# A change to a kernel

A Trainium2 kernel in raw Bass. Each change is traced through the code before it is run; then its result is given, and at the end why.

## The inputs

From the reference program:

~~~python
D_MODEL = 1024
BATCH = 1
SEQ = 512
DEPTH = 1
ATT_PATTERNS = ((128, 1), (512, 4), (2048, 16))
ATT_GROUPS = len(ATT_PATTERNS)
ATT_HEADS = 8
ATT_HEAD_DIM = 64
ATT_WIDTH = ATT_HEADS * ATT_HEAD_DIM
ATT_BLOCK = 128
RWKV_WIDTH = D_MODEL
RWKV_HEAD_DIM = 64
RWKV_HEADS = RWKV_WIDTH // RWKV_HEAD_DIM
DECAY_LORA = 64
AAA_LORA = 64
GATE_LORA = 160
D_FF = 2816
CONV_WIDTH = 3
N_BRANCHES = 2
ATT_IN = ATT_GROUPS * 3 * ATT_WIDTH
RWKV_IN = 3 * RWKV_WIDTH + DECAY_LORA + AAA_LORA + GATE_LORA
GATE_IN = N_BRANCHES * D_MODEL
N_IN = ATT_IN + RWKV_IN + GATE_IN
RMS_EPS = 1e-6
GN_EPS = 64e-5
CHUNK = 64
Q_BLOCK = 128
MLA_HEADS = 8
MLA_NOPE = 64
MLA_ROPE = 32
MLA_QK = MLA_NOPE + MLA_ROPE
MLA_V = 64
Q_LORA = 256
KV_LORA = 128
ROPE_BASE = 10000.0
CA_HEADS = 8
CA_HEAD_DIM = 64
LEFT_CHUNKS = 8
BAND = (LEFT_CHUNKS + 1) * CHUNK
MAX_REL = 256
MLA_WIDTH = MLA_HEADS * MLA_V
CA_WIDTH = CA_HEADS * CA_HEAD_DIM
N_GROUPS = 4
EXPERTS_PER_GROUP = 8
TOP_K = 2
EXPERT_FF = 256
def setup_inputs(seed=0):
    out = dict(first_inputs(seed))
    for name, value in second_inputs(seed + 1).items():
        if name != "x":
            out[name + "_2"] = value
    return out
def setup_inputs(seed=0):
    import zlib
    import numpy as np
    out = dict(_drawn_inputs(seed))
    spreads = {}
    factors = {'norm1_w': 2.967,
     'b_gate': 4.536,
     'w2': 7.34,
     'a0': 4.233,
     'k_k': 4.53,
     'k_a': 3.9,
     'lnx_w': 4.505,
     'lnx_b': 7.19,
     'conv_b': 3.769,
     'g_mix_2': 4.79,
     'g_q_2': 8.0,
     'g_kv_2': 8.0,
     'b_rg_2': 18.691,
     'b_re_2': 17.972,
     'g_final_2': 7.793,
     'g_ffn_2': 5.404}
    for name, (base, spread) in spreads.items():
        noise = np.random.default_rng([zlib.crc32(name.encode()), seed]).standard_normal(out[name].shape)
        drawn = base * np.exp(spread * noise) if base else spread * noise
        out[name] = __import__('jax').numpy.asarray(drawn.astype(out[name].dtype))
    for name, factor in factors.items():
        out[name] = (out[name] * factor).astype(out[name].dtype)
    return out
~~~

## The kernel

This version passes the check below. Parts that the changes do not touch are left out, as marked.

~~~python
from contextlib import ExitStack
import numpy as np
# ... lines 3 to 8 stand in the diff
AX = mybir.AxisListType
P = 128
T = 512
D = 1024
KT = D // P
R = 4
SLOT = 2048
EPS = 1e-6
GN_EPS = 64e-5
KAPPA = float(np.exp(-0.5))
C = 64
NCH = T // C
# ... lines 21 to 33 left out
def shape_constants():
    p = np.arange(P)[:, None]
    parts = []
    at = {}
    def add(name, a):
        at[name] = (sum(x.shape[1] for x in parts), a.shape[1])
# ... lines 40 to 66 left out
    return np.concatenate(parts, axis=1), at
CONSTS, CONST_AT = shape_constants()
NCONST = CONSTS.shape[1]
PHASES = [("ada1", 24), ("lora", 2), ("rkv", 12), ("rw_out", 8), ("qk", 12), ("v", 6), ("at_out", 8), ("w_o", 4),
          ("up", 22), ("down", 12), ("ada2", 24), ("in2", 9), ("lat2", 14), ("mla_out", 8), ("band_out", 8),
          ("w_out2", 4), ("moe", 96)]
FIRST, _n = {}, 0
for _name, _k in PHASES:
    FIRST[_name] = _n
# ... lines 76 to 79 left out
for _b in LEVELS:
    PRODUCTS += [(f"y{_b}", "AD")] + ([(f"x{_b}", "D")] if _b != LEVELS[-1] else []) + [(f"xT{_b}", "D")]
PRODUCTS += [("w1", "AD"), ("sav", "AD"), ("z", "AD"), ("r", "D"), ("y0", "AD"), ("g", "D"), ("h", "AD")]
PNAMES = [n for n, _ in PRODUCTS]
PER_QUAD = {e: 2 * sum(e in who for _, who in PRODUCTS) for e in "AD"}
def emptied(quad, product, sub, engine):
    i = PNAMES.index(product)
    n = 2 * sum(engine in who for _, who in PRODUCTS[:i])
# ... lines 88 to 92 left out
class Link:
    def __init__(self, eng, sem):
        self.eng, self.sem, self.n, self.off = eng, sem, 0, 0
    def __call__(self, ins):
        ins.then_inc(self.sem, 1)
        self.n += 1
        return self.n + self.off
    def done(self, ins):
# ... lines 101 to 107 stand in the diff
        ring = sb("ring", [P, R, SLOT])
        const = sb("const", [P, CONST_AT["near"][0]])
        cols = sb("cols", [P, NCOL])
        mod = sb("mod", [P, 48])[:, :]
        small = sb("small", [P, 160])
        hT = sb("hT", [P, KT, T])[:, :, :]
        arena = sb("arena", [P, 37888])
        ps = ctx.enter_context(nc.psum_tensor("ps", [P, 8, 512], F32))
        def area(at, *dims):
            n = int(np.prod(dims))
            v = arena[:, at:at + n]
# ... lines 119 to 130 left out
        x_in = area(20480, KT, T)
# ... lines 132 to 141 left out
        merged = area(30720, KT, T)
        gate = area(28416, 2, T)
        QK = area(0, 24, T)
        VT = area(12288, 4, 1536)
        masks = area(18432, 1792)
        near, every4, every16 = masks[:, 0:256], masks[:, 256:768], masks[:, 768:1280]
        xT = area(0, KT, T)
# ... lines 149 to 154 stand in the diff
        VA = area(14848, 4, T)
        QB, KB, VB = area(16896, 4, T), area(18944, 4, T), area(20992, 4, T)
        BT = area(23040, 8, T)
        CH = area(27136, T)
        COS, SIN = area(27648, T), area(28160, T)
        PROB2 = ([area(28672 + i * T, T) for i in range(2)], [area(at, T) for at in (29696, 36352)],
                 [area(30208 + i * T, T) for i in range(2)])
# ... lines 162 to 166 left out
        merged2, gate2 = area(6656, KT, T), area(4096, 2, T)
# ... lines 168 to 172 left out
        WR, BRT = area(12288, KT, 36), area(12576, 36)
# ... lines 174 to 179 left out
        SEL, F1, F2 = [area(15136 + 128 * i_, 4, 32) for i_ in range(3)]
# ... lines 181 to 183 left out
        WGT, ROW0, RANK2, RANK_IN, WGT_IN = [area(15804 + 8 * i_, 8) for i_ in range(5)]
# ... lines 185 to 188 left out
        OMU, OKA, GAIN = small[:, 20:47], small[:, 48:56], small[:, 56:64]
# ... lines 190 to 192 left out
        full = [sem(f"full{i}") for i in range(R)]
        half_done = sem("half_done")
        freed = {"A": sem("freed_by_act"), "D": sem("freed_by_dve")}
        act_link, dve_link, pool_link = sem("act_link"), sem("dve_link"), sem("pool_link")
        got_const, got_x, got_lora, got_g2, got_masks, got_x1 = [sem(n) for n in (
            "got_const", "got_x", "got_lora", "got_g2", "got_masks", "got_x1")]
        squared, summed, rooted, normed = sem("squared"), sem("summed"), sem("rooted"), sem("normed")
        mod_ready, row_copied, mod_turned = sem("mod_ready"), sem("row_copied"), sem("mod_turned")
        scaled = sem("scaled")
        lora_ready = sem("lora_ready")
        made = sem("made")
        emptA, emptD = sem("emptied_by_act"), sem("emptied_by_dve")
        chan, cum, decay, maskp = sem("chan_ready"), sem("cum_ready"), sem("decay_ready"), sem("masked_by_pool")
        stepped, state_ready = sem("stepped"), sem("state_ready")
        y_made, mean_made, var_made, g_made = sem("y_made"), sem("mean_made"), sem("var_made"), sem("g_made")
        y_added, centred, y_sq, y_root, y_final = [sem(n) for n in (
            "y_added", "centred", "y_squared", "y_rooted", "y_final")]
        gate_ready = sem("gate_ready")
# ... lines 211 to 216 stand in the diff
        lat_sq, lat_sum, lat_root, lat_ready = [sem("latent_" + n) for n in ("squared", "summed", "rooted", "ready")]
        angled, rotated, band_ready = sem("angled"), sem("sines"), sem("band_ready")
        routed, route_exp, h2_made, h2_ready, selected, ranked, counted, rounds_ready, indexed = [sem(n) for n in (
            "logits_made", "route_exp", "h2_made", "h2_ready", "selected", "ranked", "counted", "rounds_ready", "indexed")]
        gu_done, down_made, placed, gathered, xe_ready, silu_m, mhid = [sem(n) for n in (
            "gate_up_done", "down_made", "placed", "gathered", "tokens_ready", "moe_silu", "moe_hidden")]
        copied = {"A": sem("result_by_act"), "D": sem("result_by_dve")}
        y_stored = [sem("results_stored_even"), sem("results_stored_odd")]
        fetched = [sem(f"fetched{i}") for i in range(4)]
        mixed, mix_turned, round_link, half_mixed, round_held = [sem(n) for n in ("mixed", "mix_turned", "round_link", "half_mixed", "round_held")]
        tail_link, out_scaled = sem("tail_link"), sem("out_scaled")
        stored = sem("stored")
        HALVES = {"ada1": (0, 1), "lora": (0, 3), "rkv": (0, 24), "rw_out": (8, 8), "qk": (12, 12), "v": (6, 6),
                  "at_out": (8, 8), "w_o": (0, 8), "up": (0, 44), "down": (0, 8),
                  "ada2": (0, 1), "in2": (9, 8), "lat2": (14, 14), "mla_out": (8, 8), "band_out": (8, 8),
                  "w_out2": (0, 8), "moe": (0, 8)}
        BEFORE, na, nd = {}, 0, 0
        for ph, _k in PHASES:
# ... lines 235 to 240 stand in the diff
                    pe.wait_ge(freed[e], BEFORE[phase][e])
        def bc(v, n):
            return v.unsqueeze(2).broadcast_to([v.shape[0], v.shape[1], n])
        def rep(v, n):
            return v.unsqueeze(1).broadcast_to([v.shape[0], n, v.shape[1]])
        def chunks(v):
            return v.rearrange("p (c k) -> p c k", k=C)
# ... lines 248 to 278 left out
        for parts_, us_ in ((parts1, units), (parts_mla, units), (parts_band, units)):
            for i_, u_ in enumerate(us_):
                TURNED.append((TURNED[-1] if TURNED else 0) + -(-parts_(u_, i_)["tiles"] // 4))
        block = ctx.enter_context(nc.Block())
        @block.sync
        def _(sp):
# ... lines 285 to 288 left out
            def load(src, parts=P):
                m = n[0]
                n[0] += 1
                if m >= R:
                    sp.wait_ge(half_done, 2 * (m - R) + 2)
                size = src.shape[1] * src.shape[2]
                dst = ring[0:parts, m % R, 0:size].rearrange("p (k c) -> p k c", c=src.shape[2])
                sp.dma_start(dst, src).then_inc(full[m % R], 16)
            def wcols(w, c0, nc_=256):
                return w.rearrange("(k p) c -> p k c", p=P)[:, :, c0:c0 + nc_]
            def stream(w, count, at=0, step=256):
                first = n[0]
                wv = w.rearrange("(k p) c -> p k c", p=P)
                with sp.Fori(0, count // R) as i:
                    for j in range(R):
                        m = first + j
                        sp.wait_ge(half_done, i * (2 * R) + (2 * (m - R) + 2))
                        sp.dma_start(ring[:, m % R, :].rearrange("p (k c) -> p k c", c=256),
                                     wv[:, :, bass.ds(i * (R * 256) + (at + j * 256), 256)]).then_inc(full[m % R], 16)
# ... lines 308 to 313 left out
            stream(a["w_ada"], 20, at=4 * 256)
# ... lines 315 to 335 left out
            for g in range(3):
# ... lines 337 to 339 left out
                if g == 0:
                    sp.wait_ge(half_done, 2 * FIRST["qk"])
# ... lines 342 to 350 left out
            for g in range(4):
                load(wcols(a["w_o"], g * 256))
                if g == 0:
                    sp.wait_ge(scored, len(units))
                    sp.dma_start(xT, xv).then_inc(got_x1, 16)
            upv = a["w_up"].rearrange("(k p) (g c) -> p g k c", p=P, g=2)
            first = n[0]
            def up_load(m, j):
                for g in range(2):
                    dst = ring[:, m % R, :].rearrange("p (g k c) -> p g k c", g=2, c=P)[:, g]
                    sp.dma_start(dst, upv[:, g, :, j]).then_inc(full[m % R], 8 * 2)
            with sp.Fori(0, 5) as i:
                for j in range(R):
                    m = first + j
                    sp.wait_ge(half_done, i * (2 * R) + (2 * (m - R) + 2))
                    up_load(m, bass.ds(i * (R * P) + j * P, P))
            for j in range(20, 22):
                m = first + j
                sp.wait_ge(half_done, 2 * (m - R) + 2)
# ... lines 370 to 389 left out
            for w, at in ((a["w_oa_2"], 1952), (a["w_ob_2"], 1952 + D)):
                for g in range(4):
                    load(wcols(a["w_in_2"], at + g * 256))
# ... lines 393 to 400 left out
            first = n[0]
            sp.wait_ge(half_done, 2 * first)
            sp.wait_ge(rounds_ready, 1)
            rounds = sp.value_load(NRD[0:1, 0:1].bitcast(I32), min_val=1, max_val=T // SLOTS)
            with sp.Fori(0, rounds) as r:
                with sp.Fori(0, 8) as i:
                    for j in range(4):
                        step = r * 32 + i * 4 + j
                        for part, w, c_ in ((0, gv, 256), (1, uv, 256), (2, wd, D)):
                            m = first + 3 * j + part
                            sp.wait_ge(*((down_made, step + 1), (gu_done, step * 2 + 1), (gu_done, step * 2 + 2))[part])
                            sp.dma_start(ring[:, m % R, :].rearrange("p (k c) -> p k c", c=c_),
                                         w[:, bass.ds(i * 4 + j, 1)].rearrange("p e k c -> p (e k) c")).then_inc(full[m % R], 16)
            sp.wait_ge(out_scaled, KT)
            sp.dma_start(a["out"].rearrange("(k p) t -> p k t", p=P), hT).then_inc(stored, 16)
            sp.wait_ge(stored, 16)
# ... lines 417 to 426 stand in the diff
                pe.wait_ge(full[m % R], full_value(m))
                return m
            def half(m, hf, bank, rhs, width=P, kts=KT, out=None, start=True, stop=True, inc=1, cols_=256, slot_=None):
                w = ring[:, m % R, 0:kts * cols_].rearrange("p (k c) -> p k c", c=cols_)
                dst = ps[0:width, bank, :] if out is None else out
                for k in range(kts):
                    mm = pe.matmul(dst, w[:, k, hf * P:hf * P + width], rhs(k),
                                   start=(start and k == 0), stop=(stop and k == kts - 1))
                mm.then_inc(half_done, inc)
# ... lines 436 to 440 left out
            def norm_sum(k_norm):
                pe.wait_ge(squared, k_norm + 1)
                for k in range(KT):
                    mm = pe.matmul(ps[:, 6, :], ones, hT[:, k, :], start=(k == 0), stop=(k == KT - 1))
                mm.then_inc(summed, 1)
            def ada(block_no, cvec):
                def turn(at, j):
                    for hf in range(2):
                        o = ps[:, 7, at + hf:at + hf + 1] if isinstance(at, int) else ps[:, 7, bass.ds(at + hf, 1)]
                        mm = pe.matmul(o, MROW[0:1, j % 4, hf * P:hf * P + P], ones[0:1, 0:1], start=True, stop=True)
                    return mm
                def one_slot(i, s_):
                    m = first + s_
                    pe.wait_ge(full[m % R], i * 16 + full_value(m))
                    pe.wait_ge(row_copied, i * 4 + (24 * block_no + s_ + 1))
                    w = ring[:, m % R, :].rearrange("p (k c) -> p k c", c=256)
                    for k in range(KT):
                        mm = pe.matmul(ps[0:1, s_ % 4, 0:256], cvec(k), w[:, k, :], start=(k == 0), stop=(k == KT - 1))
                    mm.then_inc(half_done, 2)
                    if s_ >= 2:
                        turn(i * 8 + 2 * (s_ - 2), s_ - 2)
                first = n[0]
                one_slot(0, 0)
                one_slot(0, 1)
                with pe.Fori(0, 3) as i:
# ... lines 466 to 468 left out
                with pe.Fori(0, 2) as i:
# ... lines 470 to 478 left out
            def h_(k):
                return hT[:, k, :]
            if stop < 1:
                return
            pe.wait_ge(normed, 1)
            drain_psum(pe, "lora")
            m = slot()
            half(m, 0, 0, h_)
            half(m, 1, 1, h_)
            m = slot()
            half(m, 0, 2, h_, width=32, cols_=32, inc=2)
# ... lines 490 to 520 left out
            for q in range(4):
# ... lines 522 to 529 left out
                def projected(m, hf, i):
                    hh = q * 6 + i
                    if hh >= 4:
                        pe.wait_ge(freed["D"], BEFORE["rkv"]["D"] + hh - 3)
# ... lines 534 to 549 left out
                pe.wait_ge(freed["D"], BEFORE["rkv"]["D"] + 6 * q + 6)
# ... lines 551 to 646 left out
            def gated_projection(phase, rhs, kts):
                drain_psum(pe, phase)
                for g in range(4):
                    m = slot()
                    for hf in range(2):
                        i = 2 * g + hf
                        if i >= 2:
                            pe.wait_ge(freed["A"], BEFORE[phase]["A"] + i - 1)
                        half(m, hf, i % 2, h_)
                    m = slot()
                    for hf in range(2):
                        i = 2 * g + hf
                        if i >= 2:
                            pe.wait_ge(freed["D"], BEFORE[phase]["D"] + i - 1)
# ... lines 661 to 664 left out
            def alternate(phase, hh):
                if hh >= 4:
                    e = "AD"[hh % 2]
                    pe.wait_ge(freed[e], BEFORE[phase][e] + (hh - 4) // 2 + 1)
# ... lines 669 to 674 left out
            def token_major(phase, count):
                drain_psum(pe, phase)
                for t in range(count):
                    m = slot()
                    w = ring[:, m % R, :].rearrange("p (k c) -> p k c", c=256)
                    for hf in range(2):
                        hh = 2 * t + hf
                        alternate(phase, hh)
                        for tt in range(2):
                            tok = (2 * hf + tt) * P
                            for k in range(KT):
                                mm = pe.matmul(ps[:, hh % 4, tt * 256:tt * 256 + 256], hT[:, k, tok:tok + P],
                                               w[:, k, :], start=(k == 0), stop=(k == KT - 1))
                        mm.then_inc(half_done, 1)
            token_major("v", 6)
            drain_psum(pe, "at_out")
            def attend(u0, us, parts_of, s_banks):
                def scores(i):
# ... lines 693 to 695 left out
                    for q_, ks, bk, n_ in parts_of(us[i], i)["scores"]:
                        for t_, (l, x) in enumerate(ks):
# ... lines 698 to 712 left out
                def weigh(i):
# ... lines 714 to 718 left out
                    for t_, v in enumerate(vs):
# ... lines 720 to 749 left out
            for t in range(4):
                m = slot()
                for hf in range(2):
                    hh = 2 * t + hf
                    if hh >= 4:
                        pe.wait_ge(freed["D"], BEFORE["w_o"]["D"] + hh - 3)
                    half(m, hf, hh % 4, lambda k: merged[:, k, :])
            norm_sum(1)
            pe.wait_ge(normed, 2)
# ... lines 759 to 779 stand in the diff
            for mm_ in range(4):
                for part, kts in enumerate((8, 8, 6)):
                    m = slot()
                    for hf in range(2):
                        hh = 2 * mm_ + hf
                        if hh >= 4 and part == 0:
                            pe.wait_ge(freed["D"], BEFORE["down"]["D"] + hh - 3)
                        half(m, hf, hh % 4, lambda k, part=part: hid[:, part * 8 + k, :], kts=kts,
# ... lines 788 to 794 left out
            pe.wait_ge(normed, 4)
            drain_psum(pe, "in2")
            o = 0
            for t in range(7):
                m = slot()
                for hf in range(1 if t == 2 else 2):
                    alternate("in2", o)
                    half(m, hf, o % 4, h_, cols_=P if t == 2 else 256, inc=2 if t == 2 else 1)
                    o += 1
            def token_slots(phase, o, count, src, kts):
                for t in range(count):
                    m = slot()
                    w = ring[:, m % R, 0:kts * 256].rearrange("p (k c) -> p k c", c=256)
                    for hf in range(2):
# ... lines 809 to 814 left out
                        mm.then_inc(half_done, 1)
                        o += 1
            token_slots("in2", o, 2, h_, KT)
# ... lines 818 to 830 left out
            for t in range(4):
                m = slot()
                for hf in range(2):
                    alternate("lat2", o)
                    w = ring[:, m % R, 0:P]
                    pe.matmul(ps[0:64, o % 4, :], w[:, hf * 64:hf * 64 + 64], KV, start=True, stop=True).then_inc(half_done, 1)
# ... lines 837 to 847 left out
            for t in range(4):
                m = slot()
                for hf in range(2):
                    hh = 2 * t + hf
                    if hh >= 4:
                        pe.wait_ge(freed["D"], BEFORE["w_out2"]["D"] + hh - 3)
                    half(m, hf, hh % 4, lambda k: merged2[:, k, :])
            norm_sum(4)
            pe.wait_ge(normed, 5)
# ... lines 857 to 883 left out
            first = n[0]
            def gather(value, par, hf):
                pe.wait_ge(placed, value)
# ... lines 887 to 893 left out
            with pe.Fori(0, rounds) as r:
                with pe.Fori(0, 8) as i:
                    for j in range(4):
# ... lines 897 to 900 left out
                        for part in range(2):
                            m = first + 3 * j + part
                            pe.wait_ge(full[m % R], r * 384 + i * 48 + full_value(m))
# ... lines 904 to 912 left out
                        pe.wait_ge(full[m % R], r * 384 + i * 48 + full_value(m))
# ... lines 914 to 923 left out
            for k in range(KT):
                if k >= 2:
                    pe.wait_ge(freed["D"], BEFORE["moe"]["D"] + k - 1)
# ... lines 927 to 931 left out
        def _(act):
            lk = Link(act, act_link)
            act.wait_ge(got_const, 32)
            def norm_squares(k_norm, src):
                act.activation(hT, src, ACT.Square).then_inc(squared, 1)
# ... lines 937 to 939 left out
            def copy_rows(phase, i, slots_):
                for s_ in slots_:
                    act.wait_ge(half_done, i * 8 + (2 * FIRST[phase] + 2 * s_ + 2))
                    act.activation(MROW[0:1, s_ % 4, :], ps[0:1, s_ % 4, 0:256], ACT.Copy).then_inc(row_copied, 1)
# ... lines 944 to 954 left out
            act.activation(small[:, 5:6], ZERO, ACT.Copy).then_inc(row_copied, 2)
# ... lines 956 to 962 left out
            for i, (dst, rows) in enumerate(((LOW, P), (GLO, P), (GLO2, 32))):
                act.wait_ge(half_done, 2 * FIRST["lora"] + (1, 2, 4)[i])
                act.activation(dst[0:rows], ps[0:rows, i, :], ACT.Copy if False else ACT.Identity,
                               scale=OMU[0:rows, 24 + i:25 + i], bias=ZERO[0:rows]).then_inc(scaled, 1)
            act.wait_ge(freed["D"], BEFORE["lora"]["D"] + 1)
            act.activation(LOW[0:64], LOW[0:64], ACT.Tanh).then_inc(act_link, 1)
            act.wait_ge(freed["D"], BEFORE["lora"]["D"] + 3)
# ... lines 970 to 972 left out
            act.activation(ZSINK, ZERO, ACT.Copy).then_inc(lora_ready, 1)
# ... lines 974 to 976 left out
            def empty_half(q, name, s, dst):
                made_wait(q, name, s)
                act.activation(dst[0:64], ps[0:64, 4 + 2 * s, :], ACT.Copy).then_inc(emptA, 1)
            for q in range(4):
# ... lines 981 to 989 left out
                def scale_own(i):
                    part, hf = STREAMED[i // 2], i % 2
                    act.wait_ge(half_done, 2 * FIRST["rkv"] + q * 6 + i + 1)
# ... lines 993 to 1021 left out
                for s in range(2):
                    j = 2 * q + s
                    made_wait(q, "y0", s)
                    act.activation(Y0[0:64, j, :], ps[0:64, 4 + 2 * s, :], ACT.Copy).then_inc(emptA, 1)
                for s in range(2):
                    j = 2 * q + s
                    made_wait(q, "h", s)
                    act.activation(ST[0:64, :, j, :], chunks(ps[0:64, 4 + 2 * s, :]), ACT.Copy).then_inc(emptA, 1)
# ... lines 1030 to 1046 left out
            def gates(phase, at):
                for g in range(4):
                    for hf in range(2):
                        i = 2 * g + hf
                        act.wait_ge(half_done, 2 * FIRST[phase] + 4 * g + hf + 1)
                        if i >= 2:
                            act.wait_ge(freed["D"], BEFORE[phase]["D"] + i - 1)
                        elif i == 0:
                            act.wait_ge(freed["D"], BEFORE[phase]["D"])
                        gb, bias = (gate, col("b_gate", at + i)) if at is not None else (gate2, ZERO)
# ... lines 1057 to 1062 left out
            act.wait_ge(freed["D"], BEFORE["qk"]["D"])
            for i in range(12):
                act.wait_ge(half_done, 2 * FIRST["qk"] + 2 * i + 1)
                act.activation(QK[:, 2 * i, :], ps[:, 2 * i % 4, :], ACT.Copy).then_inc(freed["A"], 1)
            for i in range(6):
                act.wait_ge(half_done, 2 * FIRST["v"] + 2 * i + 1)
                act.activation(VT[:, 0:2, i * 256:i * 256 + 256], ps[:, 2 * i % 4, :].rearrange("p (a b) -> p a b", b=256),
                               ACT.Copy).then_inc(freed["A"], 1)
            turn_n = [0]
            def attend(u0, us, parts_of, prob, probT, OT):
# ... lines 1073 to 1078 left out
                def copies(i):
# ... lines 1080 to 1083 left out
                    for t_ in range(0, n_, 4):
# ... lines 1085 to 1088 left out
                        act.activation(probT[u % 2][:, t_ * P:(t_ + k) * P], ps[:, 4 + g % 2, 0:k * P], ACT.Copy).then_inc(turnedS, 1)
                def out_copy(i):
# ... lines 1091 to 1093 left out
                    act.activation(OT[:, :, qt * P:qt * P + P], ps[:, 3, :].rearrange("p (a b) -> p a b", b=P),
                                   ACT.Copy).then_inc(oready, 1)
# ... lines 1096 to 1101 left out
                        out_copy(i - 1)
                out_copy(len(us) - 1)
            attend(0, units, parts1, PROB1[0], PROB1[1], OT1)
            gates("at_out", 0)
            if stop < 4:
                return
            act.wait_ge(freed["D"], BEFORE["up"]["D"])
# ... lines 1109 to 1114 stand in the diff
            def up_scale(jj, hb, cb):
                for g in range(2):
                    act.wait_ge(half_done, hb(2 * jj + g + 1))
                    if jj >= 2:
                        act.wait_ge(hidd, cb(jj - 1))
                    act.activation(cvt[jj % 2][g], ps[:, (2 * jj + g) % 4, :], ACT.Identity,
                                   scale=up_col(2, g, jj, cb), bias=up_col(3, g, jj, cb)).then_inc(convd, 1)
            def up_silu(jj, hb, cb, db):
                act.wait_ge(freed["D"], db(2 * jj + 1))
                act.activation(sil[:, jj % 2, :], cvt[jj % 2][0], ACT.Silu).then_inc(silud, 1)
            def up_col(tap, g, jj, cb):
                base = (COL_AT["conv_w"] + tap * 44 if tap < 3 else COL_AT["conv_b"]) + g * FT
                i = cb(jj)
                return cols[:, base + i:base + i + 1] if isinstance(i, int) else cols[:, bass.ds(i + base, 1)]
# ... lines 1129 to 1140 stand in the diff
            if stop < 5:
                return
            act.activation(C2S, col("c_2", 0, 8), ACT.Silu).then_inc(silu_c, 1)
            def squares3():
                act.wait_ge(normed, 3)
                norm_squares(3, xT)
            modulation_rows("ada2", squares3, lambda: norm_root(3))
            act.wait_ge(angled, 1)
            act.activation(ANG[:, 0:2, :], ANG[:, 0:2, :], ACT.Sin, bias=ZERO).then_inc(rotated, 1)
            def psum_out(phase, o, dst, src, v):
                act.wait_ge(half_done, 2 * FIRST[phase] + v)
                act.activation(dst, src, ACT.Copy).then_inc(freed["A"], 1)
# ... lines 1153 to 1161 left out
            act.wait_ge(freed["D"], BEFORE["in2"]["D"] + 1)
# ... lines 1163 to 1178 left out
            act.wait_ge(freed["D"], BEFORE["moe"]["D"])
            act.wait_ge(half_done, 2 * FIRST["moe"])
            norm_squares(4, xT)
# ... lines 1182 to 1186 left out
            for g in range(8):
                act.wait_ge(h2_made, g + 1)
                act.activation(H2T[:, g // 2, g % 2 * 512:g % 2 * 512 + 512], ps[:, 4 + g % 2, :], ACT.Copy).then_inc(h2_ready, 1)
            for b in range(2):
                act.activation(SINK[:, b:b + 1], ZERO, ACT.Copy).then_inc(copied["A"], 1)
                act.activation(SINK[:, 2 + b:3 + b], ZERO, ACT.Copy).then_inc(y_stored[b], 16)
# ... lines 1193 to 1195 left out
            def tokens(value, par, hf):
                act.wait_ge(gathered, value)
                act.activation(XE[:, par, 4 * hf:4 * hf + 4].rearrange("p k s -> p (k s)"), ps[:, hf, :], ACT.Copy).then_inc(xe_ready, 1)
            tokens(1, 0, 0)
            tokens(2, 0, 1)
            with act.Fori(0, rounds) as r:
                with act.Fori(0, 8) as i:
                    for j in range(4):
# ... lines 1204 to 1210 left out
                        act.activation(YO[0:SLOTS, par, 0:512], ps[0:SLOTS, 4 + 2 * par, :], ACT.Copy).then_inc(copied["A"], 1)
# ... lines 1212 to 1216 left out
            act.wait_ge(freed["D"], BEFORE["moe"]["D"] + 8)
            norm_squares(5, xT)
            norm_root(5)
        @block.gpsimd
        def _(pool):
# ... lines 1222 to 1224 left out
            for q in range(4):
                for li, b in enumerate(LEVELS):
                    for s in range(2):
                        dst = tmp[s][6 if li % 2 == 0 else 8]
                        if li == 0 and s == 0:
                            pool.wait_ge(made, 2 * np_ * q + 2 * PNAMES.index("rkT") + 2)
                            pool.wait_ge(emptD, emptied(q, "rkT", 1, "D"))
# ... lines 1232 to 1241 stand in the diff
            pool.wait_ge(bias_row, 16)
            pool.tensor_copy(BROW[0:8, 0:255], BROW[0:8, 255:256].broadcast_to([8, 255])).then_inc(pool_link, 1)
            pool.wait_ge(pool_link, 1)
            pool.dma_start(a["bias_scratch"], BROW[0:8, :].unsqueeze(1).broadcast_to([8, P, 640])).then_inc(bias_out, 16)
            pool.wait_ge(bias_out, 16)
            pool.dma_start(BT, bass.AP(a["bias_scratch"].tensor, 127, [[639, P], [P * 640, 8], [1, T]])).then_inc(got_bias, 16)
            if stop < 6:
                return
            pool.wait_ge(half_done, 2 * FIRST["w_out2"])
            pool.wait_ge(freed["D"], BEFORE["w_out2"]["D"])
# ... lines 1252 to 1257 left out
            with pool.Fori(0, rounds) as r:
# ... lines 1259 to 1268 left out
        def _(dve):
            lk = Link(dve, dve_link)
            tt, ts, stt = dve.tensor_tensor, dve.tensor_scalar, dve.scalar_tensor_tensor
# ... lines 1272 to 1277 left out
            lk.done(ts(OMU, col("mu", 0, 27), -1.0, 1.0, ALU.mult, ALU.add))
            ts(OKA, col("k_a", 0, 8), -1.0, 1.0, ALU.mult, ALU.add).then_inc(mod_ready, 1)
            def modulation(phase, bias):
                dve.wait_ge(mod_turned, 1 if phase == "ada1" else 2)
                lk.done(tt(mod[:], ps[:, 7, 0:48], bias, ALU.add))
            def gain(which, w):
                lk.done(ts(GAIN, mod[:, which * 24 + 8:which * 24 + 16], 1.0, None, ALU.add))
                lk.done(tt(GAIN, GAIN, w, ALU.mult))
            def norm_scale(k_norm, src, dst):
                dve.wait_ge(rooted, k_norm + 1)
                lk.done(dve.reciprocal(RSTD, RSTD))
                lk.done(tt(dst, src, rep(RSTD, KT), ALU.mult))
            def norm_apply(k_norm, src, g, shift, dst, scaled_=False):
                if not scaled_:
                    norm_scale(k_norm, src, dst)
                for k in range(KT):
                    if shift is None:
                        ins = ts(dst[:, k, :], dst[:, k, :], g[:, k:k + 1], None, ALU.mult)
                    else:
                        ins = ts(dst[:, k, :], dst[:, k, :], g[:, k:k + 1], shift[:, k:k + 1], ALU.mult, ALU.add)
                    if k == KT - 1:
                        ins.then_inc(normed, 1)
            dve.wait_ge(got_x, 16)
            norm_scale(0, x_in, hT)
            modulation("ada1", col("b_ada", 0, 48))
            gain(0, col("norm1_w", 0, 8))
            ts(ONE, ZERO, 1.0, None, ALU.add).then_inc(freed["D"], 1)
            norm_apply(0, x_in, GAIN, mod[:, 0:8], hT, scaled_=True)
# ... lines 1306 to 1314 left out
            for i, (dst, rows) in enumerate(((LOW, P), (GLO, P), (GLO2, 32))):
# ... lines 1316 to 1325 left out
            def empty_masked(q, name, s, dst, mask):
                made_wait(q, name, s)
                for e in range(2):
                    r, b = bank_rows(s, e)
                    ins = tt(chunks(dst[r]), chunks(ps[r, b, :]), rep(mask[r], NCH), ALU.mult)
                    if e == 0:
                        lk(ins)
                    else:
                        ins.then_inc(emptD, 1)
            def empty_added(q, name, s, dst, src, out3=None):
                made_wait(q, name, s)
                for e in range(2):
                    r, b = bank_rows(s, e)
                    ins = tt(dst[r], ps[r, b, :], src[r], ALU.add)
                    if e == 0:
                        lk(ins)
                    else:
                        ins.then_inc(emptD, 1)
            for q in range(4):
# ... lines 1345 to 1347 left out
                def complete(i):
                    dve.wait_ge(freed["D"], BEFORE["rkv"]["D"] + 6 * q + i)
                for s in range(2):
# ... lines 1351 to 1353 left out
                    tt(t_[6], t_[5], t_[3], ALU.subtract).then_inc(cum, 1)
# ... lines 1355 to 1439 left out
            for c in range(1, NCH - 1):
                dve.wait_ge(stepped, c)
                for e in range(2):
                    r = slice(e * 64, e * 64 + 64)
                    v = ST[r, c].rearrange("p j k -> p (j k)")
                    ins = tt(v, ps[r, 4 + 2 * (c % 2) + e, :], v, ALU.add)
                    if e == 0:
                        lk(ins)
                    else:
                        ins.then_inc(state_ready, 1)
            def y_add(j):
                dve.wait_ge(y_made, j + 1)
                for e in range(2):
                    r = slice(e * 64, e * 64 + 64)
                    ins = tt(Y0[r, j, C:T], ps[r, 4 + 2 * (j % 2) + e, C:T], Y0[r, j, C:T], ALU.add)
                    if e == 0:
                        lk.done(ins)
                    else:
                        ins.then_inc(y_added, 1)
# ... lines 1459 to 1478 left out
            def gated(phase, first, gate, merged):
                for i in range(8):
                    g, hf = divmod(i, 2)
                    dve.wait_ge(half_done, 2 * FIRST[phase] + 4 * g + 2 + hf + 1)
                    dve.wait_ge(freed["A"], BEFORE[phase]["A"] + i + 1)
                    if first:
# ... lines 1485 to 1491 left out
            dve.wait_ge(freed["A"], BEFORE["qk"]["A"])
            for i in range(12):
                dve.wait_ge(half_done, 2 * FIRST["qk"] + 2 * i + 2)
                dve.tensor_copy(QK[:, 2 * i + 1, :], ps[:, (2 * i + 1) % 4, :]).then_inc(freed["D"], 1)
            for i in range(6):
                dve.wait_ge(half_done, 2 * FIRST["v"] + 2 * i + 2)
                dve.tensor_copy(VT[:, 2:4, i * 256:i * 256 + 256],
                                ps[:, (2 * i + 1) % 4, :].rearrange("p (a b) -> p a b", b=256)).then_inc(freed["D"], 1)
            def attend(u0, us, parts_of, prob, otok):
                def peaks(i):
# ... lines 1502 to 1507 left out
                    for g, (_, _, bk, n_) in enumerate(pt["scores"]):
                        ins = dve.tensor_tensor_reduce(out=prob[u % 2][:, o:o + n_], in0=ps[:, bk, 0:n_], in1=pt["masks"][g],
# ... lines 1510 to 1512 left out
                        if g == len(pt["scores"]) - 1:
                            ins.then_inc(masked, 1)
                        else:
                            lk(ins)
# ... lines 1517 to 1520 left out
                    ts(NM[:, u % 2:u % 2 + 1], PK[:, u % 2, 3:4], -pt["scale"], None, ALU.mult).then_inc(peaked, 1)
# ... lines 1522 to 1525 left out
                def outs(i):
# ... lines 1527 to 1532 left out
                    ts(otok[w % 2][:, pt["out"]], ps[:, 6 + u % 2, 0:64], RD[:, u % 2:u % 2 + 1], None, ALU.mult).then_inc(outed, 1)
# ... lines 1534 to 1546 left out
            dve.wait_ge(got_x1, 16)
            def residual(phase, gcol, wait_to=None):
                for i in range(8):
                    if phase == "down":
                        dve.wait_ge(half_done, 2 * FIRST[phase] + 6 * (i // 2) + 4 + i % 2 + 1)
                    else:
                        dve.wait_ge(half_done, 2 * FIRST[phase] + i + 1)
                    stt(xT[:, i, :], ps[:, i % 4, :], mod[:, gcol + i:gcol + i + 1], xT[:, i, :],
# ... lines 1555 to 1561 stand in the diff
                    dst, bank = cvt[jj % 2][g], (2 * jj + g) % 4
                    dve.wait_ge(convd, 2 * cb(jj) + (g + 1) if isinstance(cb(jj), int) else cb(jj) * 2 + (g + 1))
                    stt(dst[:, 1:T], ps[:, bank, 0:T - 1], up_col(1, g, jj, cb), dst[:, 1:T], ALU.mult, ALU.add).then_inc(dve_link, 1)
                    dve.wait_ge(dve_link, lbase(g + 1))
                    stt(dst[:, 2:T], ps[:, bank, 0:T - 2], up_col(0, g, jj, cb), dst[:, 2:T], ALU.mult, ALU.add).then_inc(freed["D"], 1)
                dve.wait_ge(silud, cb(jj) + 1)
                dve.wait_ge(freed["D"], (cb(jj) * 2) + (D0 + 2))
                i = cb(jj)
                h_out = hid[:, i, :] if isinstance(i, int) else hid[:, bass.ds(i, 1), :].rearrange("p a t -> p (a t)")
                tt(h_out, sil[:, jj % 2, :], cvt[jj % 2][1], ALU.mult).then_inc(hidd, 1)
            def up_col(tap, g, jj, cb):
                base = COL_AT["conv_w"] + tap * 44 + g * FT
                i = cb(jj)
                return cols[:, base + i:base + i + 1] if isinstance(i, int) else cols[:, bass.ds(i + base, 1)]
            l0 = lk.n
            for jj in range(2):
                up_slot(jj, lambda v: v, lambda v: l0 + 2 * jj + v)
            with dve.Fori(0, 5) as i:
                for jj in range(2, 2 + R):
                    up_slot(jj, lambda v: i * 4 + v, lambda v: i * 8 + (l0 + 2 * jj + v))
            lk.n = l0 + 44
            residual("down", 40)
            norm_apply(2, xT, col("norm_f_w", 0, 8), None, xT)
            if stop < 5:
                return
            norm_scale(3, xT, hT)
            modulation("ada2", col("b_ada_2", 0, 48))
            gain(0, col("g_mix_2", 0, 8))
            ts(ONE, ZERO, 1.0, None, ALU.add).then_inc(freed["D"], 1)
            norm_apply(3, xT, GAIN, mod[:, 0:8], hT, scaled_=True)
# ... lines 1592 to 1596 left out
            PI_ = float(np.nextafter(np.float32(np.pi), np.float32(0)))
            lk.done(dve.tensor_copy(ANG[:, 2, :], ANG[:, 3, :].bitcast(I32)))
            lk.done(ts(ANG[:, 2, :], ANG[:, 2, :], cst("freq"), None, ALU.mult))
            for i_, quarter in enumerate((0.0, 0.25)):
                o_, tr = ANG[:, i_, :], ANG[:, 3, :]
                lk.done(ts(tr, ANG[:, 2, :], 1.0 / (2 * np.pi), quarter, ALU.mult, ALU.add))
                lk.done(ts(tr, tr, ROUND, -ROUND, ALU.add, ALU.add))
# ... lines 1604 to 1606 left out
                lk.done(ts(o_, o_, quarter * 2 * np.pi, PI_, ALU.add, ALU.min))
                ins = ts(o_, o_, -PI_, None, ALU.max)
                if i_ == 0:
                    lk.done(ins)
                else:
                    ins.then_inc(angled, 1)
            dve.wait_ge(rotated, 1)
            lk.done(ts(SIN, ANG[:, 0, :], cst("rotsign"), None, ALU.mult))
# ... lines 1615 to 1620 left out
            def psum_out(phase, dst, src, v):
                dve.wait_ge(half_done, 2 * FIRST[phase] + v)
                dve.tensor_copy(dst, src).then_inc(freed["D"], 1)
# ... lines 1624 to 1635 left out
            dve.wait_ge(freed["A"], BEFORE["in2"]["A"] + 3)
            dve.wait_ge(freed["D"], BEFORE["in2"]["D"] + 2)
# ... lines 1638 to 1641 left out
            for h in range(8):
                dve.wait_ge(half_done, 2 * FIRST["lat2"] + 2 * h + 2)
                tt(ROT[r, h % 2, :], ps[r, (2 * h + 1) % 4, :], SIN[r], ALU.mult).then_inc(freed["D"], 1)
                dve.wait_ge(freed["A"], BEFORE["lat2"]["A"] + h + 1)
                dve.wait_ge(freed["D"], BEFORE["lat2"]["D"] + h + 1)
# ... lines 1647 to 1653 left out
            ts(ONE, ZERO, 1.0, None, ALU.add).then_inc(band_ready, 1)
# ... lines 1655 to 1691 left out
            tt(ex[:, :, 4], M2, M1, ALU.subtract).then_inc(route_exp, 1)
# ... lines 1693 to 1717 left out
            for b in range(2):
                ts(SINK[:, 4 + b:5 + b], ZERO, 1.0, None, ALU.add).then_inc(copied["D"], 1)
                ts(SINK[:, 6 + b:7 + b], ZERO, 1.0, None, ALU.add).then_inc(down_made, 1)
                ts(SINK[:, 8 + b:9 + b], ZERO, 1.0, None, ALU.add).then_inc(gu_done, 1)
# ... lines 1722 to 1740 left out
            with dve.Fori(0, rounds) as r:
                ts(RANK_IN, RANK2, 0.0, SLOTS - 1.0, ALU.max, ALU.min).then_inc(round_link, 1)
# ... lines 1743 to 1747 left out
                ts(RANK2, RANK2, -float(SLOTS), None, ALU.add).then_inc(round_link, 1)
# ... lines 1749 to 1762 left out
                        dve.tensor_copy(YO[0:SLOTS, par, 512:D], ps[0:SLOTS, 5 + 2 * par, :]).then_inc(copied["D"], 1)
                dve.wait_ge(placed, r * 32 + 34)
                ts(RM, RM, -float(SLOTS), None, ALU.add).then_inc(round_link, 1)
# ... lines 1766 to 1773 left out
            for k in range(KT):
                dve.wait_ge(mix_turned, k + 1)
                stt(xT[:, k, :], ps[:, 2 + k % 2, :], mod[:, 40 + k:41 + k], xT[:, k, :], ALU.mult, ALU.add).then_inc(freed["D"], 1)
# ... lines 1777 to 1780 left out
            tt(hT, xT, rep(RSTD, KT), ALU.mult).then_inc(tail_link, 1)
            dve.wait_ge(tail_link, 2)
            for k in range(KT):
                ts(hT[:, k, :], hT[:, k, :], col("g_final_2", k), None, ALU.mult).then_inc(out_scaled, 1)
# ... lines 1785 to 1831 left out
~~~

## The check

Each version is built for the chip and then run in the instruction-level simulator with its race detector on. The run must end, and the outputs must be finite and agree with the reference within bounds. A version can fail by a data race, a semaphore race, a deadlock, NaN or inf, wrong values, a read of memory that it has not written, or a refusal by the build. The simulator fills memory that was never written with NaN and refuses most reads of bytes that still belong to an earlier tile.

## Change 1, to the kernel above

~~~diff
--- before.py
+++ after.py
@@ -3,6 +3,7 @@
 import concourse.bass as bass
 from concourse import mybir
 F32 = mybir.dt.float32
+F32R = mybir.dt.float32r
 I32 = mybir.dt.int32
 ACT = mybir.ActivationFunctionType
 ALU = mybir.AluOpType
@@ -101,7 +102,9 @@
         self.eng.wait_ge(self.sem, self(ins))
 def build(nc, a, stop=99):
     with ExitStack() as ctx:
+        offset_of = {}
         def sb(name, shape, dt=F32):
+            offset_of[name] = nc.sbuf_base
             return ctx.enter_context(nc.sbuf_tensor(name, shape, dt))
         def sem(name):
             return ctx.enter_context(nc.semaphore(name))
@@ -149,6 +152,12 @@
         hid = area(4096, FT, T)
         cvt = [[area(16384 + (s * 2 + i) * T, T) for i in range(2)] for s in range(2)]
         sil = area(18432, 2, T)
+        def rounded(name, at, *shape):
+            return nc.alloc_sbuf_tensor_at(name, [P, *shape], F32R, offset=at)
+        H_HIGH = rounded("h_high", offset_of["arena"] + 19456 * 4, KT, T)
+        H_LOW = rounded("h_low", offset_of["hT"], KT, T)
+        W_HIGH = rounded("w_high", offset_of["arena"] + 23552 * 4, 2, SLOT)
+        W_LOW = rounded("w_low", offset_of["ring"], R, SLOT)
         QL, KV = area(4096, 2, T), area(5120, T)
         KR, KRS = area(5632, T), area(6144, T)
         QA, KA = area(6656, 8, T), area(10752, 8, T)
@@ -211,6 +220,7 @@
         scored, masked, peaked, probbed, turned, turnedS, weighed, outed, oturned, oready, recipd = [sem(n) for n in (
             "scored", "masked", "peaked", "probbed", "turned", "turned_copied", "weighed", "outed",
             "out_turned", "out_ready", "reciprocal_ready")]
+        h_piece, h_high, w_high, w_low = [sem(n) for n in ("h_piece", "h_high_made", "weights_high_made", "weights_low_made")]
         convd, silud, hidd = sem("conv_scaled"), sem("silu_ready"), sem("hidden_ready")
         silu_c, got_bias, got_pos, got_router = sem("silu_c"), sem("got_bias"), sem("got_positions"), sem("got_router")
         bias_row, bias_out = sem("bias_row"), sem("bias_out")
@@ -235,6 +245,10 @@
             BEFORE[ph] = {"A": na, "D": nd}
             x_, y_ = HALVES.get(ph, (0, 0))
             na, nd = na + x_, nd + y_
+        def full_value(m):
+            up0, up1 = FIRST["up"], FIRST["up"] + 22
+            ups = sum(1 for x in range(up0, min(m, up1 - 1) + 1) if x % R == m % R)
+            return 16 * (m // R + 1 + ups)
         def drain_psum(pe, phase):
             for e in "AD":
                 if BEFORE[phase][e]:
@@ -417,10 +431,6 @@
         @block.tensor
         def _(pe):
             n = [0]
-            def full_value(m):
-                up0, up1 = FIRST["up"], FIRST["up"] + 22
-                ups = sum(1 for x in range(up0, min(m, up1 - 1) + 1) if x % R == m % R)
-                return 16 * (m // R + 1 + ups)
             def slot():
                 m = n[0]
                 n[0] += 1
@@ -759,21 +769,24 @@
             drain_psum(pe, "up")
             first = n[0]
             def up_slot(m, fv, hbase):
-                pe.wait_ge(full[m % R], fv)
+                pe.wait_ge(w_low, fv)
                 for g in range(2):
-                    w = ring[:, m % R, :].rearrange("p (g k c) -> p g k c", g=2, c=P)[:, g]
+                    wl, wh = [v.rearrange("p (g k c) -> p g k c", g=2, c=P)[:, g]
+                              for v in (W_LOW[:, m % R, :], W_HIGH[:, (m - first) % 2, :])]
                     if hbase is not None:
                         pe.wait_ge(freed["D"], hbase + g)
                     for k in range(KT):
-                        mm = pe.matmul(ps[:, (2 * (m - first) + g) % 4, :], w[:, k, :], h_(k), start=(k == 0), stop=(k == KT - 1))
+                        for i_, (w_, x_) in enumerate(((wl, H_HIGH), (wh, H_LOW), (wh, H_HIGH))):
+                            mm = pe.matmul(ps[:, (2 * (m - first) + g) % 4, :], w_[:, k, :], x_[:, k, :],
+                                           start=(k == 0 and i_ == 0), stop=(k == KT - 1 and i_ == 2))
                     mm.then_inc(half_done, 1)
             D0 = BEFORE["up"]["D"]
             for j in range(2):
-                up_slot(first + j, full_value(first + j), None)
+                up_slot(first + j, j + 1, None)
             with pe.Fori(0, 5) as i:
                 for j in range(2, 2 + R):
                     m = first + j
-                    up_slot(m, i * 32 + full_value(m), i * (2 * R) + (D0 + 2 * j - 3))
+                    up_slot(m, i * R + (j + 1), i * (2 * R) + (D0 + 2 * j - 3))
             n[0] += 22
             pe.wait_ge(hidd, FT)
             drain_psum(pe, "down")
@@ -1109,6 +1122,16 @@
             act.wait_ge(half_done, 2 * FIRST["up"])
             norm_squares(1, xT)
             norm_root(1)
+            up_first = FIRST["up"]
+            def weights_high(j, i=0):
+                m = up_first + j
+                act.wait_ge(full[m % R], full_value(m) + 32 * i)
+                act.activation(W_HIGH[:, j % 2, :], ring[:, m % R, :], ACT.Copy).then_inc(w_high, 1)
+            weights_high(0)
+            weights_high(1)
+            for k in range(KT):
+                act.wait_ge(h_piece, k + 1)
+                act.activation(H_HIGH[:, k, :], hT[:, k, :], ACT.Copy).then_inc(h_high, 1)
             act.wait_ge(normed, 2)
             H0 = 2 * FIRST["up"]
             D0 = BEFORE["up"]["D"]
@@ -1129,12 +1152,19 @@
             ident_ = (lambda v: H0 + v), (lambda v: v), (lambda v: D0 + v)
             for jj in range(2):
                 up_scale(jj, ident_[0], ident_[1])
+                weights_high(jj + 2)
                 up_silu(jj, *ident_)
-            with act.Fori(0, 5) as i:
+            with act.Fori(0, 4) as i:
                 for jj in range(2, 2 + R):
                     f = (lambda v: i * 8 + (H0 + v)), (lambda v: i * 4 + v), (lambda v: i * 8 + (D0 + v))
                     up_scale(jj, f[0], f[1])
+                    weights_high(jj + 2, i)
                     up_silu(jj, *f)
+            for jj in range(18, 22):
+                up_scale(jj, ident_[0], ident_[1])
+                if jj < 20:
+                    weights_high(jj + 2)
+                up_silu(jj, *ident_)
             act.wait_ge(freed["D"], BEFORE["ada2"]["D"])
             norm_squares(2, xT)
             norm_root(2)
@@ -1232,10 +1262,19 @@
                         if li >= 2:
                             pool.wait_ge(made, 2 * np_ * q + 2 * PNAMES.index(f"y{LEVELS[li - 2]}") + s + 1)
                         pool.tensor_tensor(chunks(dst), chunks(tmp[s][5]), rep(cst(f"level{b}"), NCH), ALU.mult).then_inc(maskp, 1)
+            def weights_low(j, value):
+                pool.wait_ge(w_high, value)
+                slot_ = (FIRST["up"] + j) % R
+                pool.tensor_tensor(W_LOW[:, slot_, :], ring[:, slot_, :], W_HIGH[:, j % 2, :].bitcast(F32), ALU.subtract).then_inc(w_low, 1)
+            for j in range(2):
+                weights_low(j, j + 1)
+            with pool.Fori(0, 5) as i:
+                for j in range(2, 2 + R):
+                    weights_low(j, i * R + (j + 1))
             if stop < 5:
                 return
-            pool.wait_ge(half_done, 2 * FIRST["up"])
-            pool.wait_ge(freed["D"], BEFORE["up"]["D"])
+            pool.wait_ge(half_done, 2 * FIRST["down"])
+            pool.wait_ge(freed["D"], BEFORE["down"]["D"])
             pool.dma_start(BROW[0:8, 255:640], a["rel_reversed"][:, 0:385]).then_inc(bias_row, 16)
             pool.dma_start(CH, a["consts"][:, CONST_AT["chunked"][0]:CONST_AT["chunked"][0] + T]).then_inc(got_pos, 16)
             pool.dma_start(ANG[:, 3, :].bitcast(I32), a["positions"].partition_broadcast(P)).then_inc(got_pos, 16)
@@ -1555,7 +1594,13 @@
                         ALU.mult, ALU.add).then_inc(freed["D"], 1)
             residual("w_o", 16)
             gain(1, col("norm2_w", 0, 8))
-            norm_apply(1, xT, GAIN, mod[:, 24:32], hT)
+            norm_scale(1, xT, hT)
+            for k in range(KT):
+                ts(hT[:, k, :], hT[:, k, :], GAIN[:, k:k + 1], mod[:, 24 + k:25 + k], ALU.mult, ALU.add).then_inc(h_piece, 1)
+            for k in range(KT):
+                dve.wait_ge(h_high, k + 1)
+                ins = tt(H_LOW[:, k, :], hT[:, k, :], H_HIGH[:, k, :].bitcast(F32), ALU.subtract)
+            ins.then_inc(normed, 1)
             D0, H0 = BEFORE["up"]["D"], 2 * FIRST["up"]
             def up_slot(jj, cb, lbase):
                 for g in range(2):
~~~

### Trace

1. The diff, hunk by hunk.
   - a: adds the `F32R` name.
   - b: `sb` records `nc.sbuf_base` under each tensor's name.
   - c: four F32R views at fixed offsets: `H_HIGH` (arena 19456), `H_LOW` over `hT`, `W_HIGH` (arena 23552, two slots), `W_LOW` over `ring`.
   - d: semaphores `h_piece`, `h_high`, `w_high`, `w_low`.
   - e: `full_value` moves from the tensor block to `build`.
   - f: PE up slots wait on `w_low` and run three products per k into banks `(2j+g) % 4`.
   - g: ACT makes `W_HIGH` and `H_HIGH`; its up loop splits into 2 + 16 + 4 slots.
   - h: Pool makes `W_LOW`; its later DMAs wait on "down" instead of "up".
   - i: DVE makes `hT` by pieces, then `H_LOW`, then increments `normed`.

2. Space in the arena, in floats. `xT` is 0..4096, `hid` is 4096 + 22·512 = 15360, `cvt` is 16384..18432 and `sil` is 18432..19456. `H_HIGH` is 8·512 = 4096, so 19456..23552. `W_HIGH` is 2·2048, so 23552..27648, below 37888. The live up-phase areas are disjoint. The new tensors alias old bytes, so there is no growth to sum.

3. Who else uses 19456..27648? Earlier there are `x_in` and the masks (18432..20224), with attention buffers partly out of print. ACT reaches `weights_high(0)` after `half_done` at `2 * FIRST["up"]`, after `act.wait_ge(freed["D"], BEFORE["up"]["D"])` and after `norm_root(1)`. All w_o halves and DVE residuals are then finished, and those follow attention. Later come `BT` (23040..27136) and `CH` (27136..27648), which overlap both `H_HIGH` and `W_HIGH`. Pool now waits `half_done >= 2 * FIRST["down"]`, which needs the last up matmul. The moved wait closes that overlap.

4. Does moving Pool's wait remove something another engine needs early? The printed consumers of `got_pos` and `angled` lie in the second half, after `norm_apply(2…)`. DVE's up and down code does not wait on Pool's DMAs, so Pool waiting for up's end makes no cycle in print.

5. The `full` counts. An up slot takes two DMAs of 16 each, so 32 per use of a slot; `full_value(m)` counts the additional 16 in `ups`. ACT waits `full_value(m) + 32 * i` for j = jj+2.
   - i = 0: j = 4..7.
   - i = 3: base j 4..7 plus 12 gives 16..19, each value 96 above its base.
   - The tail, jj = 18 and 19, makes j = 20 and 21 with plain values.
   With the starts 0,1 and 2,3 this is 22 slots. Two DMAs share a semaphore, but the wait is for their full sum, so no partial completion satisfies it. The next load of that slot waits for its old `half_done`, which follows ACT's wait through `w_high` and `w_low`. No early increment can fill the count.

6. Pool's chain. j = 0,1 wait 1 and 2. The loop waits `i * R + (j + 1)`: 3..6 first, 11..14 at i = 2, 19..22 at i = 4. The slot `(FIRST["up"] + j) % R` and parity `j % 2` repeat every four, so Python constants inside the loop suit each trip. The subtraction reads ring and writes the same elements; ACT has finished reading them when `w_high` arrives. PE waits the same 1, 2, 3..22 on `w_low`. These semaphores have a single incrementing engine.

7. Can ACT overwrite `W_HIGH[j % 2]` while PE or Pool still reads slot j−2? `weights_high(jj + 2)` follows `up_scale(jj…)`, whose g = 1 wait is `half_done >= H0 + 2jj + 2`, the last product of slot jj. Pool's read precedes that through `w_low`. For jj = 0 this protects parity 0 before j = 2; for jj = 19 it protects parity 1 before j = 21. Closed on every trip.

8. Ring reuse. SP waits `2 * (m - R) + 2` halves before refilling. PE still increments `half_done` once per g, on the twenty-fourth matmul. The Trainium skill's tensor engine page says MATMULs complete in program order, so that increment covers all of the slot's reads. The Pool write and the ACT read both precede it.

9. A deadlock through the new place of `weights_high(jj + 2)`, ahead of `up_silu(jj)`? It waits only for the load of slot jj+2, which needs slot jj−2 finished in PE. That is already implied by `up_scale(jj)`. DVE's wait for `silud` is delayed but not circular. PE slot jj+2 needs `freed["D"]` of D0+2jj+1+g, the conv instructions of slot jj, which need `convd` and not slot jj's `silud`. At the start, ACT waits for loads 0 and 1, which SP issues after w_o slots finish; then for `h_piece`, which DVE gives after `rooted`. No cycle.

10. The h split. DVE writes `hT[:, k]` and increments `h_piece`; ACT waits k+1, copies and increments `h_high`; DVE waits k+1 and subtracts in place. The write-read on DVE itself is ordered through ACT's round trip, which answers the vector page's warning that DRAIN does not protect such reads. `normed` rises on the last subtraction; PE waits `normed` 2 before up, and the vector queue is strict FIFO, as `norm_apply` also relies on. `normed` still rises once, so later values 3, 4 and 5 hold.

11. Values. high·low, low·high and high·high are all summed; only low·low is dropped. `start` is set only at k = 0, i_ = 0, so one clearing per bank and group; the output is 512 fp32, one bank. Four banks rotate as before.

12. ACT's loop split: jj = 0,1; i = 0..3 with 2..5 gives 2..17; then 18..21 with plain indices. `convd` and `silud` each keep their counts, 44 and 22, which DVE expects.

13. Operand legality. GPSIMD touches SBUF only. The matmul takes F32R on both sides, and each is written through an F32R view: `H_HIGH` and `W_HIGH` by ACT, `H_LOW` by DVE, `W_LOW` by Pool. `full_value(m) + 32 * i` puts the loop value on the right, where other lines write `i * 32 + …`; DVE even branches between `2 * cb(jj)` and `cb(jj) * 2`. Whether the expression accepts that order is not printed. Likewise `nc.sbuf_base` must equal the tensor's actual start; a padding rule is not shown.

14. Weighing. No ordering fault was found. The riskiest access is ACT's rewriting of `W_HIGH[j % 2]`, closed by `act.wait_ge(half_done, hb(2 * jj + g + 1))` ahead of it. The residual doubt is a build refusal over the reflected arithmetic, the recorded offsets or the F32R views. The forecast is a pass.

Verdict before the run: it passes the check (chance of passing: 73 in 100).

### Result

The version was refused by the build.

~~~text
AssertionError: SBUF tensor w_low_52 offset=16481 not aligned to 32
  line 1843, in kernel: build(nc, aps)
  line 160, in build: W_LOW = rounded("w_low", offset_of["ring"], R, SLOT)
  line 156, in rounded: return nc.alloc_sbuf_tensor_at(name, [P, *shape], F32R, offset=at)
~~~

## Trying a fix

The message refuses `w_low_52` because its offset, 16481, is not a multiple of 32. That number is `offset_of["ring"]`, passed unchanged by `W_LOW = rounded("w_low", offset_of["ring"], R, SLOT)`. The added `offset_of[name] = nc.sbuf_base` runs before `nc.sbuf_tensor` places `ring`, so it records the free pointer before any alignment: 16481 = 32 * 515 + 1. Step 13 raised this doubt without settling it. The three earlier views passed the assertion, which proves their alignment only. A repair must supply the placed start, since `W_LOW` must alias `ring` exactly. Taking the pointer after allocation and subtracting the tensor's bytes includes any leading padding. Correcting it in `sb` covers `ring`, `hT` and `arena` together; rounding only the `W_LOW` argument would leave the other two resting on the same early reading.

~~~diff
--- before.py
+++ after.py
@@ -105,6 +105,7 @@
         offset_of = {}
         def sb(name, shape, dt=F32):
-            offset_of[name] = nc.sbuf_base
-            return ctx.enter_context(nc.sbuf_tensor(name, shape, dt))
+            tensor = ctx.enter_context(nc.sbuf_tensor(name, shape, dt))
+            offset_of[name] = nc.sbuf_base - int(np.prod(shape[1:])) * 4
+            return tensor
         def sem(name):
             return ctx.enter_context(nc.semaphore(name))
~~~

The sizes of `ring`, `hT` and `arena` are 32768, 16384 and 151552 bytes per partition, all multiples of 128, so padding of an end to 32 adds nothing and the subtraction returns each true start. No space or semaphore count changes. The risk left is a pointer that does not mark the end of the placed tensor, or a later refusal that this one hid: `full_value(m) + 32 * i`, or the F32R operands. A pass is more likely than not. Chance of passing: 77 in 100.

The patched version passed the check.

The build accepts the patched version and the check passes, so the patch cures the fault and gives up no part of the change; it was not run on a chip. The start of `ring` is not printed, so that `W_LOW` lies exactly over it is borne out by the passing check. The factor 4 fits the 4-byte tensors recorded here; another dtype passed as `dt` to `sb` would need its own size.

## Why change 1 failed

The build requires a fixed-offset tensor to start at a multiple of 32; the rule comes from the message. The Trainium skill's SBUF page asks for element-size alignment, 4 bytes here, and the odd recorded offset fails that too. Before the change the printed lines made no fixed-offset tensor and reached `ring` through its handle, so the raw pointer was never used as an address.

On a chip. The build refuses this version, so no program exists and nothing reaches a chip.

The trace in hindsight. Step 13 reached the deciding line, saying that `nc.sbuf_base` "must equal the tensor's actual start", and left it open. It never asked whether each of the four offsets was aligned, and step 14 kept "the recorded offsets" only as a residual doubt.

The printed code showed the weak place: the value is read before `nc.sbuf_tensor` runs, nothing rounds it, and `ring` is the first printed `sb` call, so its value rests on what was reserved earlier. The number itself could not be read from the code.

The other doubts of steps 13 and 14, the order in `full_value(m) + 32 * i` and the F32R views, are in the patched version and did not stop it. Step 3 named only `BT` and `CH` as later users; `KB` (18944..20992) and `VB` (20992..23040) also overlap `H_HIGH`, and belong to the later half. Step 3 also said that `BT` and `CH` overlap both new tensors, which holds for `BT` alone: `CH` (27136..27648) overlaps only `W_HIGH`.

To carry over. When a change aliases existing tensors through fixed byte offsets taken from the allocator's running pointer, check each recorded offset against the builder's 32-byte rule. Check too whether the pointer read before an allocation is the tensor's padded start: whatever was reserved before it may leave the pointer unaligned.
